# A change to a kernel

A Trainium2 kernel in raw Bass. Each change is traced through the code before it is run; then its result is given, and at the end why.

## The inputs

From the reference program:

~~~python
D_MODEL = 1024
BATCH = 1
SEQ = 1024
DEPTH = 1
DEC_BATCH = 8
DEC_SEQ = 4
PAST_LEN = 4096
PAGE_SIZE = 128
POOL_WINDOWS = (2, 4, 8, 16)
N_POOL_GROUPS = len(POOL_WINDOWS)
POOL_WIDTH = D_MODEL // 2
POOL_GROUP = POOL_WIDTH // N_POOL_GROUPS
POOL_HIST = max(POOL_WINDOWS) - 1
ATTN_GROUPS = ((128, 1), (512, 4), (2048, 16))
N_ATTN_GROUPS = len(ATTN_GROUPS)
HEAD_DIM = 64
HEADS_PER_GROUP = D_MODEL // 256
GROUP_WIDTH = HEADS_PER_GROUP * HEAD_DIM
ROPE_THETA = 10000.0
QB = 128
D_FF = 11 * D_MODEL // 4
CONV_W = 3
RMS_EPS = 1e-6
GATE_OFF = POOL_WIDTH + 3 * N_ATTN_GROUPS * GROUP_WIDTH
IN_WIDTH = GATE_OFF + 2 * D_MODEL
kernel_name = 'hybrid_pool_dilated_attn_convffn_step'
_drawn_inputs = setup_inputs
def setup_inputs(seed: int = 0) -> dict:
    key = jax.random.key(seed)
    ks = iter(jax.random.split(key, 32))
    def nrm(shape, scale):
        return scale * jax.random.normal(next(ks), shape, jnp.float32)
    wb = [min(w, PAST_LEN) for w, _ in ATTN_GROUPS]
    kvs = (DEPTH, DEC_BATCH)
    hd = (HEADS_PER_GROUP, HEAD_DIM)
    return {
        'x_prompt': nrm((BATCH, SEQ, D_MODEL), 1.0),
        'x_sample': nrm((DEC_BATCH, DEC_SEQ, D_MODEL), 1.0),
        'state_pool': nrm((DEPTH, DEC_BATCH, POOL_HIST, POOL_WIDTH), 1.0),
        'cache_k_w128': nrm(kvs + (wb[0],) + hd, 1.0),
        'cache_v_w128': nrm(kvs + (wb[0],) + hd, 1.0),
        'cache_k_w512': nrm(kvs + (wb[1],) + hd, 1.0),
        'cache_v_w512': nrm(kvs + (wb[1],) + hd, 1.0),
        'cache_k_w2048': nrm(kvs + (wb[2],) + hd, 1.0),
        'cache_v_w2048': nrm(kvs + (wb[2],) + hd, 1.0),
        'state_ffn_conv': nrm((DEPTH, DEC_BATCH, CONV_W - 1, 2 * D_FF), 1.0),
        'norm_mix_pre': 1.0 + nrm((DEPTH, D_MODEL), 0.05),
        'norm_mix_post': 1.0 + nrm((DEPTH, D_MODEL), 0.05),
        'norm_ffn_pre': 1.0 + nrm((DEPTH, D_MODEL), 0.05),
        'norm_ffn_post': 1.0 + nrm((DEPTH, D_MODEL), 0.05),
        'w_in': nrm((DEPTH, D_MODEL, IN_WIDTH), D_MODEL ** -0.5),
        'b_gate': nrm((DEPTH, 2 * D_MODEL), 0.1),
        'pool_w': nrm((DEPTH, N_POOL_GROUPS, POOL_GROUP, POOL_GROUP), POOL_GROUP ** -0.5),
        'pool_scale': 1.0 + nrm((DEPTH, POOL_WIDTH), 0.1),
        'w_branch_pool': nrm((DEPTH, POOL_WIDTH, D_MODEL), POOL_WIDTH ** -0.5),
        'w_branch_attn': nrm((DEPTH, GROUP_WIDTH, D_MODEL), GROUP_WIDTH ** -0.5),
        'w_out': nrm((DEPTH, D_MODEL, D_MODEL), D_MODEL ** -0.5),
        'ffn_w_up': nrm((DEPTH, D_MODEL, 2 * D_FF), D_MODEL ** -0.5),
        'ffn_conv_w': nrm((DEPTH, CONV_W, 2 * D_FF), CONV_W ** -0.5),
        'ffn_conv_b': nrm((DEPTH, 2 * D_FF), 0.02),
        'ffn_w_down': nrm((DEPTH, D_FF, D_MODEL), D_FF ** -0.5),
    }
def setup_inputs(seed=0):
    import zlib
    import numpy as np
    out = dict(_drawn_inputs(seed))
    spreads = {}
    factors = {'ffn_conv_b': 3.542}
    for name, (base, spread) in spreads.items():
        noise = np.random.default_rng([zlib.crc32(name.encode()), seed]).standard_normal(out[name].shape)
        drawn = base * np.exp(spread * noise) if base else spread * noise
        out[name] = __import__('jax').numpy.asarray(drawn.astype(out[name].dtype))
    for name, factor in factors.items():
        out[name] = (out[name] * factor).astype(out[name].dtype)
    return out
~~~

## The kernel

This version passes the check below. Parts that the changes do not touch are left out, as marked.

~~~python
from contextlib import ExitStack
import numpy as np
import concourse.bass as bass
from concourse import mybir
F32 = mybir.dt.float32
F32R = mybir.dt.float32r
ALU = mybir.AluOpType
ACT = mybir.ActivationFunctionType
AX_X = mybir.AxisListType.X
P = 128
D = 1024
KC = D // P
# ... lines 13 to 15 left out
T = TP + TS
# ... lines 17 to 19 left out
WINDOWS = ((128, 1), (512, 4), (2048, 16))
# ... lines 21 to 35 left out
HALF, BH, HK = T // 2, T // 4, KC // 2
# ... lines 37 to 52 left out
    both = np.concatenate([cos, -sin, sin], axis=1)
# ... lines 54 to 69 left out
def build(nc, io):
    ctx = ExitStack()
    with ctx:
# ... lines 73 to 150 left out
        Z = sb.end()
# ... lines 152 to 232 left out
        h2_hi, h2_f = at(Z)("h2_hi", [P, KC, T], F32R), at(Z)("h2_f", [P, KC, T])
# ... lines 234 to 240 left out
        t_lo = {1: h2_hi[:, 0:HK, HALF:T], 2: h2_lo[:, 0:HK, HALF:T], 3: h1_lo[:, 0:HK, :], 4: h1_lo[:, HK:KC, :]}
        RIGHT = {1: (h2_hi[:, 0:HK, 0:HALF], h2_lo[:, 0:HK, 0:HALF]), 2: (h2_hi[:, HK:KC, 0:HALF], h2_lo[:, HK:KC, 0:HALF]),
                 3: (h2_hi[:, HK:KC, HALF:T], h2_lo[:, HK:KC, HALF:T]), 4: (t_hi[4], t_lo[4]), 5: (t_hi[1], t_lo[1]),
# ... lines 244 to 270 left out
        RING = TW + 2 * 4 * KC * P
        wr_hi = [at(RING + 4 * KC * P * i)(f"wr_hi{i}", [P, HK, P], F32R) for i in range(4)]
# ... lines 273 to 289 left out
        PS = ctx.enter_context(nc.psum_tensor("PS", [P, 8, 512], F32))
# ... lines 291 to 304 left out
        caches = [(io[f"cache_k_w{w}"][0].rearrange("b w h d -> b w (h d)"),
                   io[f"cache_v_w{w}"][0].rearrange("b w h d -> b w (h d)")) for w, _ in WINDOWS]
        outs = {(n, g, s): io[f"{n}{WINDOWS[g][0]}_{s}"][0].rearrange("b w h d -> b w (h d)")
# ... lines 308 to 354 left out
        ht_done = [sem(f"ht_done{n}") for n in range(2)]
# ... lines 356 to 470 left out
        def _(sp):
# ... lines 472 to 510 left out
            def cached(which, g, b):
                _, dil = WINDOWS[g]
# ... lines 513 to 653 left out
            with sp.Fori(0, NB) as b:
                for a, name in ((0, "k"), (1, "v")):
                    load_up(b * 2 + (a + 1))
                    load_history(b * 2 + (a + 1))
                    for g, (w, _) in enumerate(WINDOWS):
# ... lines 659 to 715 left out
        def _(pool):
# ... lines 717 to 774 left out
            for g, (w, _) in enumerate(WINDOWS):
# ... lines 776 to 839 left out
        def _(pe):
# ... lines 841 to 846 left out
            def turn_tile(u, tiles, n, s, bank):
                pe.wait_ge(hn_ready[u], n + 1)
                pe.wait_ge(ht_done[u], n + 1)
# ... lines 850 to 858 left out
            def v_slot(g, n):
# ... lines 860 to 864 left out
                if g == 0:
                    pe.wait_ge(ht_done[0], n + 1 + 2)
# ... lines 867 to 916 left out
            def turn_probs(g, u):
# ... lines 918 to 921 left out
                for h in range(NH):
                    for _, blk in blocks_of(g, u):
# ... lines 924 to 927 left out
            def weigh_values(g, u):
# ... lines 929 to 935 left out
                for h in range(NH):
                    for _, blk in blocks:
# ... lines 938 to 1058 left out
                pe.transpose(PS[:, 6, NG * P:NG * P + DH], oT[:, :], ident[0:DH, 0:DH]).then_inc(s_turned, 1)
            def turn_sample():
                pe.wait_ge(s_rows_in, 16 * (NG * NH + 2 * NT * NH + 1))
                pe.wait_ge(c_lo, 4 + 1)
                for c in range(2):
                    last = pe.transpose(PS[:, 7, c * TS:(c + 1) * TS], sat[:, c * P:(c + 1) * P], ident[0:TS, 0:TS])
                last.then_inc(c_turned, 1)
            def branch(j, bank):
                if j == 0:
                    pe.wait_ge(ba_split, 2)
                    pe.wait_ge(c_lo, 5 + 1)
                    pe.wait_ge(sga_done, 1)
                elif j < KC - 1:
                    pe.wait_ge(ba_used, j)
                else:
                    pe.wait_ge(sga_done, KC)
                for k in range(2):
                    for n, (w, x) in enumerate(((ba_hi, attnT_hi), (ba_hi, attnT_lo), (ba_lo, attnT_hi))):
                        for b in range(NBLK):
                            last = pe.matmul(PS[:, bank + b, 0:BW], w[:, k, j * P:(j + 1) * P], x[:, k, b * BW:(b + 1) * BW],
                                             start=(k == 0 and n == 0), stop=(k == 1 and n == 2))
                last.then_inc(ba_done, 1)
            pe.wait_ge(merge_done, KC + 1)
            pe.wait_ge(p_nat, 1)
            channels(PAIR_GA, 0, KC, hT_hi, hT_lo, sig_done, KC + 1,
                     {1: turn_heads, 3: lambda: turn_attn(0), 6: lambda: turn_attn(1)})
            channels(PAIR_GA, 1, KC, hT_hi, hT_lo, merge_done, KC + 1,
                     {1: lambda: turn_attn(2), 4: lambda: turn_attn(3), 7: turn_sample})
            branch(0, 0)
            for j in range(2, KC):
                channels(PAIR_GA + j // 2, j % 2, KC, hT_hi, hT_lo, sga_done, j, first=3)
                branch(j - 1, 0)
            branch(KC - 1, 3)
            def out_tile(i):
                t0, rows = tile_of(ORDER[i])
                if i:
                    pe.wait_ge(mg_done, i + 2)
                pe.wait_ge(o_x2, i + 1)
                for k in range(KC):
                    if i == 0:
                        pe.wait_ge(wo_lo_done, k + 1)
                        pe.wait_ge(mg_done, 1 if k < KC - 2 else 2)
                    if i == 0 and k == 0:
                        pe.wait_ge(ba_used, KC - 1)
                    hi, lo = (mg_hi[i % 2] if i else mg_first)[:, k, 0:rows], mg_lo[:, k, t0:t0 + rows]
                    for j, (x, w) in enumerate(((hi, wo_hi), (hi, wo_lo), (lo, wo_hi))):
                        for b in range(2):
                            last = pe.matmul(PS[0:rows, 2 * (i % 2) + b, :], x, w[:, k, b * 512:(b + 1) * 512],
                                             start=(k == 0 and j == 0), stop=(k == KC - 1 and j == 2))
                last.then_inc(o_mm, 1)
            def turn_out(i):
                rows, bank = tile_of(ORDER[i])[1], 6 if i == 8 else 4 + 2 * (i % 2)
                pe.wait_ge(hn_ready[1], i + 1)
                pe.wait_ge(ht_done[1], i + 2 if i == 8 else i + 1)
                for c in range(KC):
                    last = pe.transpose(PS[:, bank + c // 4, (c % 4) * P:(c % 4) * P + rows],
                                        row[0:rows, c * P:(c + 1) * P], ident[0:rows, 0:rows])
                last.then_inc(ht_turned[1], 1)
            for i in range(NTILE):
                out_tile(i)
                if i:
                    turn_out(i - 1)
            def turn_tails(f):
                pe.wait_ge(ctail_done, f * 2 + 2)
                pe.wait_ge(cnat_done, f)
                for a in range(2):
                    last = pe.transpose(PS[0:2 + 2 * NB, 7, a * P:(a + 1) * P], ctail[a][:, :], ident[:, :])
                last.then_inc(ctail_t, 1)
            def turn_history(f):
                pe.wait_ge(chist_in, f * 16 + 16)
                pe.wait_ge(cedge, f)
                for a in range(2):
                    last = pe.transpose(PS[:, 6, a * P:(a + 1) * P], chist[:, a, :], ident[:, :])
                last.then_inc(chist_t, 1)
            def product(n, q, slot, bank, blocks=(0, 1)):
                hi, lo = RIGHT[n]
                pe.wait_ge(w_lo, q + (U0 + 1))
                for k in range(HK):
                    for j, (w, x) in enumerate(((wr_hi, hi), (wr_hi, lo), (wr_lo, hi))):
                        for b in blocks:
# ... lines 1139 to 1144 stand in the diff
                    pe.wait_ge(c_out, f * 7 + (U0 - 4))
                product(1, q, slot[0], 2).then_inc(p_done, 1)
                if first:
                    pe.wait_ge(o_step, 2 * NTILE)
                else:
# ... lines 1150 to 1164 stand in the diff
                else:
                    product(6, q + 2, slot[2], 4).then_inc(p_done, 1)
                    turn_history(f)
                    pe.wait_ge(u_out, f + (U0 + 1))
                    product(7, q + 3, slot[3], 2).then_inc(p_done, 1)
                pe.wait_ge(c_out, f * 7 + (U0 + 1))
                product(4, q + 4, slot[4], 0).then_inc(p_done, 1)
                if first:
                    pe.wait_ge(t_lo_done, U0 + 5)
                else:
                    turn_tails(f - 1)
                pe.wait_ge(c_out, f * 7 + (U0 + 2))
                product(5, q + 5, slot[5], 4).then_inc(p_done, 1)
                pe.wait_ge(c_out, f * 7 + (U0 + 4))
                product(3, q + 6, slot[6], 0).then_inc(p_done, 1)
            pe.wait_ge(ht_done[1], 7 + 2)
            up(0, 0, True)
            with pe.Fori(0, (FC - 2) // 4) as i:
                for r in range(1, 5):
                    up(i * 4 + r, r % 4)
            up(FC - 1, (FC - 1) % 4)
            pe.wait_ge(c_out, 7 * FC - 1 + U0)
            for G in range(3):
                tiles = [(3 * G + x, (3 * G + x) % 4, x * P) for x in range(3)]
                def part(f, n, pair, t0):
                    slot, rows = (G * FC + f) % NWD, tile_of(n)[1]
                    if n == 8:
                        passes = ((2 * TS, wd_hi), (TS, wd_lo))
                        for j, (both, w) in enumerate(passes if f < FC - 1 else passes[::-1]):
                            for b in range(2):
                                mm = pe.matmul(PS[0:both, 2 * pair + b, :], as_hi[slot][:, t0:t0 + both], w[slot][:, b * 512:(b + 1) * 512],
                                               start=(f == 0 and j == 0), stop=(f == FC - 1 and j == 1))
                        return mm
                    for j, (x, w) in enumerate(((as_hi, wd_hi), (as_hi, wd_lo), (as_lo, wd_hi))):
                        for b in range(2):
                            mm = pe.matmul(PS[0:rows, 2 * pair + b, :], x[slot][:, t0:t0 + rows], w[slot][:, b * 512:(b + 1) * 512],
                                           start=(f == 0 and j == 0), stop=(f == FC - 1 and j == 2))
                    return mm
                for f in range(FC - LATE):
                    pe.wait_ge(wd_lo_done, G * FC + f + 1)
                    for n, pair, t0 in [tiles[1], tiles[2], tiles[0]] if G == 0 else tiles:
                        if f == 0 and n == 0:
                            pe.wait_ge(c_out, 7 * FC + U0)
                        if f == 0 and n == 3:
                            pe.wait_ge(cnat_done, FC)
                        if f == 0 and n >= 4:
                            pe.wait_ge(f_free, n - 3)
                        mm = part(f, n, pair, t0)
                    mm.then_inc(wd_used, 1)
                    if G == 0 and f == 2:
                        turn_tails(FC - 1)
                late = [tiles[DOWN_ORDER[3 * G + x] - 3 * G] for x in range(3)]
                for x, (n, pair, t0) in enumerate(late):
                    for f in range(FC - LATE, FC):
                        pe.wait_ge(wd_lo_done, G * FC + f + 1)
                        mm = part(f, n, pair, t0)
                        if x == 2:
                            mm.then_inc(wd_used, 1)
                        elif f == FC - 1:
                            mm.then_inc(f_mm, 1)
        @block.scalar
        def _(act):
            def credit(s, n):
                act.nop().then_inc(s, n)
            credit(ss_done, 1)
            credit(sig_done, 1)
            def split_turned(u, n):
                t0, c0 = (TP, OWN) if n == 8 else (n * P, 0)
                bank = 2 + 2 * u + 2 * (n % 2)
                act.wait_ge(ht_turned[u], n + 1 + 2)
                act.activation(hT_hi[:, :, t0:t0 + P - c0],
                               PS[:, bank:bank + 2, :].rearrange("p b (c t) -> p (b c) t", t=P)[:, :, c0:P],
                               ACT.Copy).then_inc(ht_hi[u], 1)
                if n == 8:
                    for h in range(2):
                        act.activation(smp[h][:, :, 0:TS], PS[:, bank + h, :].rearrange("p (c t) -> p c t", t=P)[:, :, c0:P],
                                       ACT.Copy).then_inc(ht_hi[u], 1)
            act.dma_start(ident[:, :], io["c_ident"]).then_inc(ident_in, 16)
            act.dma_start(gb[:, :], io["norm_mix_pre"][0].partition_broadcast(P)).then_inc(gain_in, 16)
            act.wait_ge(pool_set, 1)
# ... lines 1245 to 1458 left out
            def out_turned(i):
# ... lines 1460 to 1464 left out
                if front:
                    act.activation(h1[:, :, t0:t0 + front], both[:, :, 0:front], ACT.Copy)
                    act.activation(h2_hi[:, 0:HK, t0:t0 + front], both[:, 0:HK, 0:front], ACT.Copy)
                act.activation(h2_hi[:, HK:KC, t0:t0 + rows], both[:, HK:KC, 0:rows], ACT.Copy).then_inc(ht_hi[1], 1)
            def split_weights(q, slot, src):
                if not isinstance(q, int) or q >= 4:
                    act.wait_ge(p_done, q + (U0 - 3))
                act.activation(wr_hi[slot][:, :, :], src, ACT.Copy).then_inc(w_hi, 1)
# ... lines 1473 to 1483 left out
            for i in range(NTILE):
# ... lines 1485 to 1489 left out
                if i == 8:
                    act.wait_ge(o_mm, 9 + 2)
                    summed(0, 0, 2, 2)
                    act.wait_ge(ht_done[1], 6 + 2)
# ... lines 1494 to 1506 left out
            act.wait_ge(ht_done[1], 9 + 2)
# ... lines 1508 to 1599 left out
        def _(dve):
            def credit(s, n):
                dve.nop().then_inc(s, n)
            credit(ht_done[0], 2)
            credit(ht_done[1], 2)
# ... lines 1605 to 1617 left out
            def low(u, n):
# ... lines 1619 to 1628 left out
                last.then_inc(ht_done[u], 1)
# ... lines 1630 to 1947 left out
            def out_turned(i):
# ... lines 1949 to 1955 left out
                if front == rows:
                    dve.tensor_tensor(h2_lo[:, :, t0:t0 + rows], both[:, :, 0:rows], h2_hi[:, :, t0:t0 + rows].bitcast(F32),
                                      ALU.subtract).then_inc(ht_done[1], 1)
                    return
                dve.tensor_tensor(t_sum[1][:, :, a:b], y12, h1[:, 0:HK, a:b], ALU.subtract).then_inc(t_step, 1)
                dve.tensor_tensor(h2_lo[:, HK:KC, t0:t0 + rows], both[:, HK:KC, 0:rows], h2_hi[:, HK:KC, t0:t0 + rows].bitcast(F32), ALU.subtract)
                if front:
                    dve.tensor_tensor(h2_lo[:, 0:HK, t0:t0 + front], both[:, 0:HK, 0:front], h2_hi[:, 0:HK, t0:t0 + front].bitcast(F32),
# ... lines 1964 to 1967 left out
                dve.nop().then_inc(ht_done[1], 1)
                steps[0] += 2
            def low_weights(q, slot, src):
                dve.wait_ge(w_hi, q + (U0 + 1))
                dve.tensor_tensor(wr_lo[slot][:, :, :], src, wr_hi[slot][:, :, :].bitcast(F32), ALU.subtract).then_inc(w_lo, 1)
# ... lines 1973 to 2151 left out
for _w, _ in WINDOWS:
# ... lines 2153 to 2155 left out
def kernel(**inputs):
# ... lines 2157 to 2165 left out
    return tuple(r.results[0][f"out_{name}"] for name, _ in _OUT)
~~~

## The check

Each version is built for the chip and then run in the instruction-level simulator with its race detector on. The run must end, and the outputs must be finite and agree with the reference within bounds. A version can fail by a data race, a semaphore race, a deadlock, NaN or inf, wrong values, a read of memory that it has not written, or a refusal by the build. The simulator fills memory that was never written with NaN and refuses most reads of bytes that still belong to an earlier tile. The race detector takes semaphore waits and drains, with what follows from them, as order. Queue order serves between TensorE's matmuls and transposes, except in the row-tile case below; on another engine it does not order a compute instruction's write after an earlier compute instruction's read, whatever the distance. It also counts as data races, when nothing orders them, two engines on one PSUM bank and 32-partition quadrant, reads included; two matmuls from different row tiles of one tiling mode into one bank and quadrant; and two Pool instructions in which different Q7 cores both read or both write the same 16 partitions, the cores being counted from each operand's start partition. A wait on an engine's compute instruction covers its earlier compute instructions. Most reads of SBUF or PSUM bytes last written under another tensor's name are refused, padding included.

## Change 1, to the kernel above

~~~diff
--- before.py
+++ after.py
@@ -1139,6 +1139,9 @@
                             last = pe.matmul(PS[:, bank + b, 0:BH], w[slot][:, k, :], x[:, k, b * BH:(b + 1) * BH],
                                              start=(k == 0 and j == 0), stop=(k == HK - 1 and j == 2))
                 return last
+            def keep_running(n):
+                for _ in range(n):
+                    pe.matmul(PS[:, 7, :], wr_hi[0][:, 0, :], h2_hi[:, 0, 0:512], start=True, stop=True)
             def up(f, r, first=False):
                 q, slot = f * 7, [(7 * r + i) % 4 for i in range(7)]
                 if not first:
@@ -1150,15 +1153,21 @@
                     pe.wait_ge(c_out, f * 7 + U0)
                 product(2, q + 1, slot[1], 0).then_inc(p_done, 1)
                 if first:
+                    pe.wait_ge(ht_done[1], 8 + 2)
+                    keep_running(5)
                     turn_out(8)
+                    keep_running(8)
                     pe.wait_ge(t_sums, TS0 + 4)
                     product(6, q + 2, slot[2], 4, (0,))
+                    keep_running(10)
                     pe.wait_ge(u_out, U0 + 1)
                     pe.wait_ge(t_lo_done, U0 + 1)
                     product(7, q + 3, slot[3], 2, (0,))
+                    keep_running(2)
                     pe.wait_ge(t_lo_done, U0 + 2)
                     product(6, q + 2, slot[2], 4, (1,)).then_inc(p_done, 1)
                     turn_history(f)
+                    keep_running(4)
                     pe.wait_ge(t_lo_done, U0 + 3)
                     product(7, q + 3, slot[3], 2, (1,)).then_inc(p_done, 1)
                     pe.wait_ge(t_sums, TS0 + 8)
~~~

### Trace

1. Diff, in order.
- Hunk 1 defines `keep_running(n)`: n full-array matmuls with `start=True, stop=True` into `PS[:, 7, :]`. The stationary operand is `wr_hi[0][:, 0, :]`, the moving operand is `h2_hi[:, 0, 0:512]`, and no semaphore is raised.
- Hunk 2 touches only the `first` arm of `up`. It adds a wait `ht_done[1] >= 8 + 2` and `keep_running(5)` before `turn_out(8)`. It adds `keep_running(8)` directly after it, then 10 after the first half of product 6, 2 after the first half of product 7, and 4 after `turn_history(f)`.

2. Operand legality. Both inputs are F32R tiles in SBUF. `wr_hi` is `[P, HK, P]`, so the stationary operand is 128x128. The output is 512 fp32 columns, 2 KiB, exactly bank 7. `h2_hi` is `[P, KC, T]`, and columns 0:512 lie inside T. Nothing is out of bounds.

3. Is `h2_hi[:, 0, 0:512]` written by then? `RIGHT[1]` is `h2_hi[:, 0:HK, 0:HALF]`, with HALF = T // 2. Tile 8 begins at TP, as `split_turned` shows, and the tiles before it have 128 columns. TP is 1024 by SEQ and TS is 32 by DEC_BATCH*DEC_SEQ, so HALF = 528. `product(1, ...)` reads the same chunk over 0:528 before any added matmul, after `pe.wait_ge(ht_done[1], 7 + 2)`. The new read covers a subset of bytes already consumed, so missing data is not a concern. Whether `t_sum`/`t_hi` tiles overlay them later is in lines left out; products 3 and 5 use other slices.

4. First group, bank 7 before `turn_out(8)`. The preceding user on PE is `turn_out(7)`: bank = 4 + 2*(7 % 2) = 6, so its chunks 4..7 go to bank 7. The credit on `ht_done[1]` is 2, so the value 10 means eight turned tiles, i = 0..7, consumed by DVE's `out_turned`. DVE's subtract uses the `h2_hi` that ACT wrote from `both`, so ACT's read precedes it. `pe.wait_ge(ht_done[1], 8 + 2)` closes this group. The original `turn_out(8)` waits for `i + 2` = 10 as well, so the added wait brings no new dependency and no deadlock.

5. `turn_out(8)`: `bank = 6 if i == 8`. The loop writes `PS[:, bank + c // 4, (c % 4) * P : ... + rows]`. c = 0..3 land in bank 6; c = 4..7 land in bank 7 at columns 0, 128, 256 and 384. The last transpose does `then_inc(ht_turned[1], 1)`. That increment tells ACT and DVE that banks 6 and 7 can be read.

6. Which instruction separates this from `keep_running(8)`? The next PE instructions are eight matmuls into `PS[:, 7, :]`, all 512 columns, with `start=True`. Between the last transpose and the first of them stands no wait; `pe.wait_ge(t_sums, TS0 + 4)` comes afterwards. Between these TensorE instructions queue order suffices, so the transposed chunks 4..7 are overwritten in order.

7. Readers of those chunks: ACT's `out_turned` does `h2_hi[:, HK:KC, t0:t0 + rows]` from `both[:, HK:KC, 0:rows]`, and DVE subtracts from `both[:, HK:KC, 0:rows]`. HK = 4, so these are chunks 4..7, the ones put in bank 7. The definition of `both` is left out, but the data has no other place. ACT's read can begin only once `ht_turned[1]` rises, and PE is then free to run its matmuls. Nothing orders the eight writes against the ACT or DVE read. The Trainium skill's PSUM page makes a TensorE write and an engine read of one bank and quadrant a collision even on disjoint columns; here the bytes are the same too. Had the race not been flagged, `h2_hi` for that tile would hold products instead of values.

8. Stationary operand: slots for r = 0 are [0,1,2,3,0,1,2]. `product(1, q, slot[0], 2).then_inc(p_done, 1)` releases slot 0. `split_weights` for q = 4 waits `p_done >= U0 + 1`, then writes `wr_hi[slot]`, slot 0. The added matmuls read `wr_hi[0]` after that release. No printed line holds the ACT write back until they finish; where the call sits on ACT is left out, so this is a second, probable race.

9. Remaining groups: `keep_running(10)` again has only `t_sums >= TS0 + 4` before it, and a data-dependent order through it cannot help the earlier group of eight. `turn_history` writes bank 6 alone, so the group of four does not strike its result. `turn_tails` is not called on the first trip.

10. Weighing: bank 7 is rewritten immediately after the transposes into it, while ACT and DVE have yet to read it, and this holds on every schedule. The weight-slot read is the lesser fault. The forecast is a data race on PSUM bank 7, met in `up(0, 0, True)`, with wrong values as its consequence if it were not reported.

Verdict before the run: it fails with a data race (chance of passing: 3 in 100).

### Result

The version failed with a data race.

~~~text
PsumBankConflict: PSUM bank conflict (core 0): Activation READ(PS) and the earlier PE WRITE(PS) both use PSUM bank 7, partitions 0-31, and nothing orders them: the earlier instruction is PE instruction #4632 and engine Activation is only synchronized with PE instructions through #4624.
Prior Instruction I-6267 :  PE Matmult out=[dt.float32@PS_set+3584:[[4096, 128], [1, 512]]] in=[dt.float32r@h2_hi_190_set:[[8448, 128], [1, 512]], dt.float32r@wr_hi0_234_set:[[512, 128], [1, 128]]] start_tensor_calc=True stop_tensor_calc=True tile_size=(128, 128) tile_position=(0, 0) 
Current Instruction I-9557 : ACT Activation wait:S[ht_turned1]>=11 out=[dt.float32r@h2_hi_190_set+5248:[[8448, 128], [1056, 4], [1, 32]]] in=[dt.float32@PS_set+3584:[[4096, 128], [128, 4], [1, 32]], 0, 1, 0] func=ActivationFunctionType.Copy  update:S[ht_hi1]++1
~~~

## Trying a fix

Steps 6 and 7 found it: PE #4632 is one of `keep_running(8)`, writing bank 7 at +3584 while the Activation, ordered only through #4624 by `ht_turned1>=11`, reads it. Idle banks supply room without a stall; step 8's released `wr_hi[0]` needs a stable stationary operand.

~~~diff
--- before.py
+++ after.py
@@ -1140,7 +1140,7 @@
                                              start=(k == 0 and j == 0), stop=(k == HK - 1 and j == 2))
                 return last
-            def keep_running(n):
+            def keep_running(n, bank):
                 for _ in range(n):
-                    pe.matmul(PS[:, 7, :], wr_hi[0][:, 0, :], h2_hi[:, 0, 0:512], start=True, stop=True)
+                    pe.matmul(PS[:, bank, :], h2_hi[:, 0, 0:P], h2_hi[:, 0, 0:512], start=True, stop=True)
             def up(f, r, first=False):
                 q, slot = f * 7, [(7 * r + i) % 4 for i in range(7)]
@@ -1155,18 +1155,18 @@
                 if first:
                     pe.wait_ge(ht_done[1], 8 + 2)
-                    keep_running(5)
+                    keep_running(5, 7)
                     turn_out(8)
-                    keep_running(8)
+                    keep_running(8, 5)
                     pe.wait_ge(t_sums, TS0 + 4)
                     product(6, q + 2, slot[2], 4, (0,))
-                    keep_running(10)
+                    keep_running(10, 5)
                     pe.wait_ge(u_out, U0 + 1)
                     pe.wait_ge(t_lo_done, U0 + 1)
                     product(7, q + 3, slot[3], 2, (0,))
-                    keep_running(2)
+                    keep_running(2, 5)
                     pe.wait_ge(t_lo_done, U0 + 2)
                     product(6, q + 2, slot[2], 4, (1,)).then_inc(p_done, 1)
                     turn_history(f)
-                    keep_running(4)
+                    keep_running(4, 3)
                     pe.wait_ge(t_lo_done, U0 + 3)
                     product(7, q + 3, slot[3], 2, (1,)).then_inc(p_done, 1)
~~~

Bank 5 was last filled by `turn_out(6)`, consumed by `ht_done[1] >= 10`, and stays idle until product 6's second half restarts it. Bank 3 is released by `u_out` and restarted by product 7's second half. Every `product(1, ...)` reads the same `h2_hi` columns, so they stay unchanged. No wait is added, so no deadlock should arise. A left-out reader of bank 5 or 3 is the remaining risk. Chance of passing: 88 in 100.

The patched version passed the check.

The run confirms that the new banks and the `h2_hi` stationary operand leave no reported fault; the patched version was not run on a chip. The patch cures the collision and adds no wait. All five groups keep their counts and places, so nothing of the change is given up. No run tested the stationary operand, or any one bank choice, alone. That no left-out line uses banks 5 and 3 meanwhile was assumed.

## Why change 1 failed

The deciding rule comes from the Trainium skill's PSUM page: two engines on one bank and quadrant need an order between them. Before the change, PE wrote nothing to bank 7 in `up(0, 0, True)` after `turn_out(8)`, so ACT and DVE could read it undisturbed.

A chip would be harmed: the page describes a collision error and wrong reads, and a write landing first would replace the transposed values.

The trace in hindsight. The forecast was right. Steps 5 to 7 decided it. Step 9 is wrong that `keep_running(10)` has only the `t_sums` wait before it: `product(6, ...)` also begins with `pe.wait_ge(w_lo, q + (U0 + 1))`. Step 10 goes too far with "on every schedule": the missing order holds on every schedule, but whether the write lands before the reads depends on timing. The last sentence of step 7 goes too far in the same way: `h2_hi` would hold products only where a write lands before ACT's read. None of these slips changes the finding that the group of eight is not ordered against the reads. Step 7 rested on the left-out definition of `both`; the message's input at +3584 settles it. Step 8's second race, on `wr_hi[0]`, is not named by the message. It remains likely and was not run alone, since ACT's call order is left out; the patched version avoids it because its stationary operand is `h2_hi[:, 0, 0:P]`.

To carry over. When filler matmuls are added to keep TensorE busy, check for each group whether another engine may still be using the target PSUM bank, and whether the weight slot they read may be rewritten before they finish.
